# A change to a kernel

A Trainium2 kernel in raw Bass. Each change is traced through the code before it is run; then its result is given, and at the end why.

## The inputs

From the reference program:

~~~python
D_MODEL = 2048
BATCH = 1
SEQ = 256
DEPTH = 1
GRID_W = 64
MIX_WIDTH = D_MODEL
CONV_WIDTH = MIX_WIDTH // 2
NA_HEADS = 16
NA_HEAD_DIM = (MIX_WIDTH - CONV_WIDTH) // NA_HEADS
NA_WIDTH = NA_HEADS * NA_HEAD_DIM
CONV_KERNEL = 31
WIN_ROWS_MAX = 8
WIN_COLS = 16
D_FF = 4 * D_MODEL
IN_COLS = 2 * CONV_WIDTH + 3 * NA_WIDTH
RMS_EPS = 1e-6
LN_EPS = 1e-5
NEG_INF = -1e30
H_A = 8
DQK_A = 128
DV_A = 256
D_A = H_A * DV_A
QK_A = H_A * DQK_A
CHUNK = 64
CONV_K = 4
H_B = 16
D_NOPE = 128
D_ROPE = 64
D_HQK = D_NOPE + D_ROPE
D_VB = 128
D_B = H_B * D_VB
Q_LORA = 512
KV_LORA = 512
Q_BLOCK = 128
ROPE_THETA = 10000.0
EPS = 1e-6
NEG_INF_2 = -1e30
SPLIT_SIZES = (QK_A, QK_A, D_A, D_A, H_A, H_A, D_A, Q_LORA, KV_LORA, D_ROPE, D_B, D_MODEL, D_MODEL)
N_IN = sum(SPLIT_SIZES)
_drawn_inputs = setup_inputs
def setup_inputs(seed=0):
    out = dict(first_inputs(seed))
    for name, value in second_inputs(seed + 1).items():
        if name != "x":
            out[name + "_2"] = value
    return out
def setup_inputs(seed=0):
    import zlib
    import numpy as np
    out = dict(_drawn_inputs(seed))
    spreads = {}
    factors = {'b_dw': 4.26,
     'conv_ln_b': 7.153,
     'rpb': 8.0,
     'norm_g_2': 8.0,
     'mlstm_norm_g_2': 8.0,
     'q_lat_g_2': 8.0,
     'kv_lat_g_2': 8.0,
     'q_norm_g_2': 8.0,
     'k_norm_g_2': 8.0}
    for name, (base, spread) in spreads.items():
        noise = np.random.default_rng([zlib.crc32(name.encode()), seed]).standard_normal(out[name].shape)
        drawn = base * np.exp(spread * noise) if base else spread * noise
        out[name] = __import__('jax').numpy.asarray(drawn.astype(out[name].dtype))
    for name, factor in factors.items():
        out[name] = (out[name] * factor).astype(out[name].dtype)
    return out
~~~

## The kernel

This version passes the check below. Parts that the changes do not touch are left out, as marked.

~~~python
from contextlib import ExitStack
from dataclasses import dataclass
import numpy as np
import concourse.bass as bass
from concourse import mybir
F32 = mybir.dt.float32
F32R = mybir.dt.float32r
I16 = mybir.dt.int16
I32 = mybir.dt.int32
ALU = mybir.AluOpType
ACT = mybir.ActivationFunctionType
AX = mybir.AxisListType
P = 128
NB = 512
NEG = -1e30
RAW = 4
RING = 5
# ... lines 18 to 113 left out
        s.first, s.last, s.pair = u, u + s.kts // s.per - 1, i % 2
# ... lines 115 to 125 left out
        self.sem, self.base = (earlier.sem, earlier.base + base) if later else (earlier, base)
class Waits:
    def __init__(self, engine):
        self.engine, self.past = engine, {}
    def wait_ge(self, sem, value):
        if isinstance(sem, Later):
            sem, value = sem.sem, sem.base + value
        if value > self.past.get(sem.name, 0):
            self.engine.wait_ge(sem, value)
            self.past[sem.name] = value
class Chain:
    def __init__(self, sem):
        self.sem, self.n = sem, 0
# ... lines 139 to 142 left out
def two_blocks(nc, d, out):
    with ExitStack() as ctx:
        def sb(name, shape, dt=F32):
            return ctx.enter_context(nc.sbuf_tensor(name, shape, dt))
        def sem(name):
            return ctx.enter_context(nc.semaphore(name))
        raw = [sb(f"raw{i}", [P, 1024]) for i in range(RAW)]
        whi = [sb(f"whi{i}", [P, 1024], F32R) for i in range(RING)]
        wlo = [sb(f"wlo{i}", [P, 1024], F32R) for i in range(RING)]
        ta_hi, ta_lo = sb("ta_hi", [P, 16, 256], F32R), sb("ta_lo", [P, 16, 256], F32R)
# ... lines 153 to 161 left out
        gps = [[ctx.enter_context(nc.psum_tensor(f"g{p}{t}", [P, NB], F32)) for t in range(2)] for p in range(2)]
        KEY0, KEYS = (0, 96), 160
        sps = [ctx.enter_context(nc.psum_tensor(f"s{i}", [P, NB], F32)) for i in range(4)]
# ... lines 165 to 185 left out
        SG = [nat(b) for b in STG]
        ST = stripes()
        by = {s.name: s for s in ST}
        NU = ST[-1].last + 1
        unit_of = [s for s in ST for _ in range(s.first, s.last + 1)]
        total_slots = 2 * NU
        def E(name):
            return 2 * by[name].last + 1
        def mm_of(name):
            return by[name].last + 1
        def split_at(u, j=1):
            return 2 * u + j + 1 if u < 2 else u + 3
# ... lines 198 to 272 left out
        od = out.rearrange("(t p) n -> p t n", p=P)
# ... lines 274 to 302 left out
        d_out = sem("d_out")
        s_hi, s_lo, s_mm, half_mm = sem("w_hi"), sem("w_lo"), sem("mm_unit"), sem("half_mm")
# ... lines 305 to 323 left out
        ya_l, ln_b, ln_n, ln_y, yc_l, mx_b, mx_a, x_a, up_s, up_l = sems(
            "ya_l", "ln_b", "ln_n", "ln_y", "yc_l", "mx_b", "mx_a", "x_a", "up_s", "up_l")
# ... lines 326 to 366 left out
        out_a = Later(ln_b, 4)
# ... lines 368 to 370 left out
        def ready(q, st, kt, t):
            n, p = st.name, kt // 2
            if st.T == "A":
                a = 0 if st.weight == "w_in" else X1 if st.weight == "w_up" else X2
                if st.weight == "w_out_2":
                    q.wait_ge(yt_h, p + 1)
                    q.wait_ge(yt_l, p + 1)
                elif a:
                    q.wait_ge(x_h, a + 2 * NORM_AT[t, p // 2] + p % 2 + 1)
                    q.wait_ge(x_l, a + 2 * NORM_AT[t, p // 2] + p % 2 + 1)
                else:
                    q.wait_ge(x_h, kt + 1)
                    q.wait_ge(x_l, kt + 1)
            elif n[0:4] == "mixc":
                q.wait_ge(yc_h, p + 1)
                q.wait_ge(yc_l, p + 1)
            elif n[0:3] == "mix":
                q.wait_ge(ya_h, p - 3)
                q.wait_ge(ya_l, p - 3)
            elif n[0:4] == "down":
                q.wait_ge(up_h, 4 * int(n[4]) + p % 4 + 1)
                q.wait_ge(up_l, 4 * int(n[4]) + p % 4 + 1)
            elif n[0:2] == "ya":
                q.wait_ge(ml_h, p + 1)
                q.wait_ge(ml_l, p + 1)
            elif n[0:2] == "yb":
                q.wait_ge(ao_h, p + 1)
                q.wait_ge(ao_l, p + 1)
            else:
                q.wait_ge(lat_h, p - 3)
                q.wait_ge(lat_l, p - 3)
# ... lines 402 to 406 left out
        for n in range(4):
            emptied[f"mixp{n}"], emptied[f"mixc{n}"], emptied[f"mixq{n}"] = (mx_c, n + 1), (mx_b, n + 1), (mx_a, (1, 2, 5, 6)[n])
            emptied[f"qk2{n}"], emptied[f"va{n}"] = (qk2_e, n + 1), (va_e, n + 1)
# ... lines 410 to 413 left out
            emptied[f"out{n}"] = (out_a, 2 * n + 2)
# ... lines 415 to 427 left out
        B1, B2 = by["up00"].first, by["qk20"].first
        TAIL, HEAD = (B1 - 4, B2 - 4, NU - 4), (B1, B2)
# ... lines 430 to 433 left out
            return 2 * u + 1
        def slots_and_splits(late=0):
            behind = {b + m: n for b in HEAD for m, n in ((3, 1), (4, 4), (5, 2), (6, 2), (7, 2), (8, 2))}
            at = {}
            for v in range(NU):
# ... lines 439 to 450 stand in the diff
        def na_parts():
            t = [(NA0[i], "s", i) for i in range(16)] + [(NA0[i] + 4, "t", i) for i in range(16)]
            return sorted(t + [(NA0[i] + 6, "o", i) for i in range(16)])
        def at_parts():
            t = [(AT0[i], "s", i) for i in range(16)] + [(AT0[i] + 4, "t", i) for i in range(16)]
            return sorted(t + [(AT0[i] + 6, "o", i) for i in range(16)])
        use = [(E(f"a{k // 2}") + 6 + k % 2, "u", k) for k in range(4)]
# ... lines 458 to 466 left out
        OUT = (4, 0, 1, 2)
# ... lines 468 to 470 left out
        def pe(e):
            q = Waits(e)
            empty = {b: [] for b in range(4)}
            def bank(b, *until):
                for s, v in empty[b]:
                    q.wait_ge(s, v)
                empty[b] = list(until)
                return sps[b]
# ... lines 479 to 484 left out
            def dense(u, j, tiles=(0, 1)):
                st = unit_of[u]
                kt = st.t0 + (u - st.first) * st.per + j
                c = st.cols
                first, last = u == st.first and j == 0, u == st.last and j == st.per - 1
                if first and ST.index(st) >= 2:
                    q.wait_ge(*((mx_a, 3) if st.name == "up00" and tiles == (0,) else emptied[ST[ST.index(st) - 2].name]))
                if j == 0 or u < 2:
                    q.wait_ge(s_hi, split_at(u, j))
                    q.wait_ge(s_lo, split_at(u, j))
                for t in tiles:
# ... lines 496 to 502 stand in the diff
                        e.matmul(o, xh, wh, start=first, stop=False)
                        e.matmul(o, xh, wl, start=False, stop=False)
                        ins = e.matmul(o, xl, wh, start=False, stop=last)
                else:
                    o = gps[st.pair][0][0:c, 0:256]
                    e.matmul(o, wh, hi[:, kt, :], start=first, stop=False)
                    e.matmul(o, wl, hi[:, kt, :], start=False, stop=False)
                    ins = e.matmul(o, wh, lo[:, kt, :], start=False, stop=last)
                if j == st.per - 1 and 1 in tiles:
# ... lines 512 to 517 stand in the diff
                        yield E(f"a{n}") + 6 + pair
                        b = bank(TBK["u", 2 * n + pair], (u_c, 2 * n + pair + 1))
                        q.wait_ge(d_cst, 16)
                        q.wait_ge(u_d, n + 1)
                        turn(b, SG[1 + 2 * n], pair).then_inc(u_t, 1)
            def qk_side():
                for m, name in enumerate(("q0", "k0", "q1", "k1")):
                    for pair in range(2):
                        yield E(name) + 2 + pair
                        b = bank(TBK["qk", 2 * m + pair], (qk_c, 2 * m + pair + 1))
                        q.wait_ge(qk_e, m + 1)
                        turn(b, SG[m % 2], pair).then_inc(qk_t, 1)
            def na_side():
                for slot, part, i in na_parts():
                    yield slot
                    pr, it = i // 2, i % 2
                    if part == "s":
                        b = bank(0, (na_e, i + 1) if pr < 4 else (na_m, i + 1))
# ... lines 536 to 543 left out
                    elif part == "t":
                        b = bank(1, (na_tc, i + 1))
# ... lines 546 to 550 left out
                    else:
                        b = bank(1, (na_x, i + 1))
# ... lines 553 to 560 left out
            def ya_side():
                for n in range(2):
                    for pair in range(2):
                        yield YA0[n] + 2 * pair
                        b = bank(TBK["ya", 2 * n + pair], (ya_h, 2 * n + pair + 1), (ya_l, 2 * n + pair + 1))
                        q.wait_ge(na_x, 8 * (n + 1))
                        turn(b, SG[2 + n], pair).then_inc(ya_t, 1)
            def ln_side():
                for g in range(4):
                    yield LNS[g]
                    t, hf = g // 2, g % 2
                    b = bank(TBK["ln", g], (ln_b, g + 1))
# ... lines 573 to 576 left out
                for pair in range(4):
                    yield LNS[4 + pair]
                    b = bank(TBK["ln", 4 + pair], (ln_z, pair + 1))
                    q.wait_ge(ln_n, 1)
                    turn(b, LNN, pair).then_inc(ln2_t, 1)
            def norm_side(b, base):
                for t, c, slot in NORM_TURNS:
# ... lines 584 to 586 left out
                    for k in (2 * i, 2 * i + 1):
                        s = bank(k % 4, (x_h, base + k + 1), (x_l, base + k + 1))
# ... lines 589 to 592 left out
            def row_side():
                yield E("small") + 6
                b = bank(0, (sm_c, 1))
# ... lines 596 to 600 left out
                b = bank(1, (row_i, 1))
# ... lines 602 to 608 left out
                b = bank(0, (row_d, 1))
# ... lines 610 to 615 left out
            def ml_side():
                for n in range(4):
# ... lines 618 to 620 left out
                    for slot, part, h in sorted(parts):
                        yield slot
                        if part == "s":
                            f1 = bank(0, (ml_st, h + 1))
# ... lines 625 to 629 left out
                        else:
                            b1, b2 = bank(2, (ml_x, h + 1)), bank(3, (ml_x, h + 1))
# ... lines 632 to 638 left out
            def uqr_side():
                for hf in range(2):
                    for pair in range(2):
                        yield E(f"uqr{hf}") + (12, 16)[hf] + 2 * pair
                        b = bank(TBK["qr", 2 * hf + pair], (qr_c, 2 * hf + pair + 1))
                        q.wait_ge(qr_v, hf + 1)
                        turn(b, SG[3], pair).then_inc(qr_t.sem, 1)
            def uqn_side():
                for i in range(4):
                    for pair in range(2):
                        yield E(f"uqn{i // 2}{i % 2}") + 2 + 2 * pair
                        b = bank(TBK["uq", 2 * i + pair], (uq_c, 2 * i + pair + 1))
                        q.wait_ge(uq_e, i + 1)
                        turn(b, SG[i % 2], pair).then_inc(uq_t.sem, 1)
            def ukn_side():
                for i in range(4):
                    hf, n = i // 2, i % 2
                    for pair in range(2):
                        yield E(f"ukn{hf}{n}") + 8 + 2 * pair
                        b = bank(TBK["uk", 2 * i + pair], (uk_c, 2 * i + pair + 1))
                        q.wait_ge(uk_m, i + 1)
                        turn(b, SG[UK[i]], pair).then_inc(uk_t.sem, 1)
                    if n == 1:
                        for pair in range(2):
                            yield E(f"ukn{hf}1") + 13 + pair
                            b = bank(TBK["kr", 2 * hf + pair], (kr_c, 2 * hf + pair + 1))
                            q.wait_ge(kr_v, hf + 1)
                            turn(b, SG[4], pair).then_inc(kr_t.sem, 1)
            def at_side():
                for slot, part, i in at_parts():
                    yield slot
                    hf, h, ct = i // 8, i % 8, (i % 8) // 2
                    if part == "s":
                        b = bank(0, (at_m, i + 1))
# ... lines 673 to 682 left out
                    elif part == "t":
                        b = bank(1 + i % 2, (at_c, i + 1))
# ... lines 685 to 688 left out
                    else:
                        b = bank(1 + i % 2, (at_x, i + 1))
# ... lines 691 to 696 left out
            def y_side():
                for k in range(4, 8):
                    yield E(f"yb1{k // 2}") + (6 if k < 6 else 8) + k % 2
                    b = bank(2 + k % 2, (yt_h, k + 1), (yt_l, k + 1))
# ... lines 701 to 706 left out
            for n in (256, 256, 256, 256, 128):
                e.matmul(sps[3][:, 0:n], junk[:, 0:P], junk[:, 0:n], start=True, stop=True)
            for g in sides:
                g.upto(-1)
            u = 0
            while u < NU:
                if u in TAIL + HEAD:
# ... lines 714 to 719 stand in the diff
                    u += 4
                    continue
                for j in range(unit_of[u].per):
                    dense(u, j)
                    if unit_of[u].cols == NB or j == unit_of[u].per - 1:
# ... lines 725 to 730 stand in the diff
            q = Waits(e)
            own = Chain(act_own)
            junk_at = [None]
            def square_sum(src, into, s, value):
# ... lines 735 to 738 left out
            def copy_scaled(st, dst, r):
                for t in range(2):
                    ins = e.activation(dst[:, t], gps[st.pair][t][:, 0:dst.shape[2]], ACT.Copy, scale=r[:, t:t + 1])
                return ins
            def tanh_scaled(st, dst, r):
                for t in range(2):
                    ins = e.activation(dst[:, t], gps[st.pair][t][:, :], ACT.Tanh, scale=r[:, t:t + 1])
                return ins
            def two(b):
                return sps[b][:, :].rearrange("p (k n) -> p k n", k=2)
# ... lines 749 to 752 left out
            def split(u):
                n = size(u)
                q.wait_ge(d_raw[u % RAW], 16 * (u // RAW + 1))
                if u >= RING:
                    q.wait_ge(s_mm, u - RING + 1)
                e.activation(whi[u % RING][:, 0:n], raw[u % RAW][:, 0:n], ACT.Copy).then_inc(s_hi, 1)
            def split_half(u, j):
                q.wait_ge(*((d_half[u], 16) if j == 0 else (d_raw[u], 16)))
                e.activation(whi[u][:, j * NB:(j + 1) * NB], raw[u][:, j * NB:(j + 1) * NB], ACT.Copy).then_inc(s_hi, 1)
            def x_side():
                for kt in range(16):
# ... lines 764 to 767 left out
                    e.activation(ta_hi[:, kt, :], XT[:, kt, :], ACT.Copy, scale=vec("pre_mix_g", kt)).then_inc(x_h, 1)
# ... lines 769 to 775 left out
            def glu_side():
                for n in range(2):
                    yield E(f"gate{n}") + 8 * (n == 0)
                    q.wait_ge(s_mm, mm_of(f"gate{n}"))
                    q.wait_ge(r_half, 1)
                    tanh_scaled(by[f"gate{n}"], SG[2 * n], r0h).then_inc(gate_t, 1)
                    yield E(f"a{n}")
                    q.wait_ge(s_mm, mm_of(f"a{n}"))
                    copy_scaled(by[f"a{n}"], SG[2 * n + 1], r0h).then_inc(a_c, 1)
# ... lines 785 to 798 left out
            def qk_side():
                for m, name in enumerate(("q0", "k0", "q1", "k1")):
                    yield E(name)
                    q.wait_ge(s_mm, mm_of(name))
# ... lines 803 to 807 left out
                    copy_scaled(by[name], SG[m % 2], RS["r0"][1]).then_inc(qk_e, 1)
# ... lines 809 to 815 left out
            def v_side():
                for n in range(2):
                    yield E(f"v{n}")
                    q.wait_ge(s_mm, mm_of(f"v{n}"))
                    q.wait_ge(rs_out, RSI["r0"])
                    copy_scaled(by[f"v{n}"], V1[:, :, n * 512:(n + 1) * 512], RS["r0"][1]).then_inc(v_e, 1)
            def na_side():
                parts = [(NA0[i], "e", i) for i in range(16)] + [(NA0[i] + 4, "c", i) for i in range(16)]
                for slot, part, i in sorted(parts + [(NA0[i] + 6, "x", i) for i in range(16)]):
                    yield slot
                    pr, it, k = i // 2, i % 2, i % 4
                    if part == "e":
                        s3 = two_heads(sps[0]) if pr < 4 else na_p[k]
# ... lines 829 to 833 left out
                    elif part == "c":
# ... lines 835 to 837 left out
                        e.activation(na_tb[i % 2], sps[1][:, :], ACT.Copy).then_inc(na_tc, 1)
# ... lines 839 to 856 left out
            def ln_side():
                for g in range(4):
# ... lines 859 to 862 left out
                    e.activation(LNN[:, t, hf * 512:(hf + 1) * 512], sps[b][:, :], ACT.Copy).then_inc(ln_c, 1)
# ... lines 864 to 884 left out
            def mix_side():
                for n in range(4):
                    yield E(f"mixp{n}")
                    q.wait_ge(s_mm, mm_of(f"mixp{n}"))
# ... lines 889 to 895 left out
                    copy_scaled_one(by[f"mixp{n}"], MP[n]).then_inc(mx_c, 1)
# ... lines 897 to 901 left out
            def norm_side(b, base, last, added, squared, ss_of, gname, ss):
# ... lines 903 to 912 left out
                for i, (t, c, slot) in enumerate(NORM_TURNS):
# ... lines 914 to 918 left out
                    q.wait_ge(s_mm, mm_of("v1") if base == X1 else mm_of("up71"))
                    for k in (2 * i, 2 * i + 1):
                        q.wait_ge(x_t, base - X1 + k + 1)
                        for m in range(2):
                            kt = 4 * c + 2 * (k % 2) + m
                            ins = e.activation(ta_hi[:, kt, t * P:(t + 1) * P], sps[k % 4][:, m * P:(m + 1) * P], ACT.Copy,
# ... lines 925 to 930 left out
            def copy_scaled_one(st, dst):
                for t in range(2):
                    ins = e.activation(dst[:, t], gps[st.pair][t][:, :], ACT.Copy)
                return ins
            def up_side():
                for i in range(16):
                    st = by[f"up{i // 2}{i % 2}"]
                    yield E(st.name)
                    q.wait_ge(s_mm, st.last + 1)
# ... lines 940 to 942 left out
                    elif i == 2:
                        q.wait_ge(mx_b, 4)
                    elif i == 3:
# ... lines 946 to 948 left out
                    for t in range(2):
                        ins = e.activation(SG[i % 4][:, t], gps[st.pair][t][:, :], ACT.Relu, scale=RS["x1"][1][:, t:t + 1])
# ... lines 951 to 954 left out
                    q.wait_ge(s_mm, mm_of("mixc3" if c == 0 else "mixq3" if c == 1 else f"down{c - 2}3"))
# ... lines 956 to 958 left out
            def down_side():
                for n in range(4):
                    yield E(f"down0{n}")
                    q.wait_ge(s_mm, mm_of(f"down0{n}"))
                    q.wait_ge(x_a, 8)
                    copy_scaled_one(by[f"down0{n}"], FN[:, :, n * 512:(n + 1) * 512]).then_inc(dn_c, 1)
# ... lines 965 to 975 left out
            def qk2_side():
                for n in range(4):
                    st, b = by[f"qk2{n}"], (0, 2, 3, 0)[n]
                    yield E(st.name)
                    q.wait_ge(s_mm, st.last + 1)
# ... lines 981 to 983 left out
            def pre_side():
                for n in range(4):
                    for pair in range(2):
                        yield E(f"qk2{n}") + 12 + 2 * pair
                        k = 2 * n + pair
                        q.wait_ge(d_turn, 64 * CBN["qk2", n] + 64)
                        q.wait_ge(x_a, 16)
                        if k >= 2:
                            q.wait_ge(qk2_r, k - 1)
                        for h in range(2):
                            ins = e.activation(PRE_W[k % 2][:, h, :, 3:259], turned(CBM["qk2", n][1])[:, h, 2 * pair:2 * pair + 2],
# ... lines 995 to 1001 stand in the diff
            def row_side():
                yield E("small")
                q.wait_ge(s_mm, mm_of("small"))
                q.wait_ge(w_cut, 32)
                e.activation(STG[1][0:80, 0:256], gps[by["small"].pair][0][0:80, 0:256], ACT.Copy).then_inc(sm_e, 1)
# ... lines 1007 to 1009 left out
                for t in range(2):
                    ins = e.activation(SM[:, t], sps[0][:, 80 * t:80 * t + 80], ACT.Copy, scale=RS["x2"][1][:, t:t + 1])
# ... lines 1012 to 1024 left out
            def va_side():
                for n in range(4):
                    st = by[f"va{n}"]
                    yield E(st.name)
                    q.wait_ge(s_mm, st.last + 1)
                    q.wait_ge(rs_out, RSI["x2"])
                    q.wait_ge(x_a, 16)
                    for t in range(2):
                        ins = e.activation(V2[:, t, 2 * n:2 * n + 2, 0:256],
                                           gps[st.pair][t][:, :].rearrange("p (h n) -> p h n", h=2), ACT.Copy,
                                           scale=RS["x2"][1][:, t:t + 1])
                    ins.then_inc(va_e.sem, 1)
            def oz_side():
                for n in range(4):
                    yield E(f"oa{n}")
                    q.wait_ge(s_mm, mm_of(f"oa{n}"))
# ... lines 1041 to 1045 left out
                    tanh_scaled(by[f"oa{n}"], SG[3], r2h).then_inc(oa_t.sem, 1)
                    yield E(f"za{n}")
                    q.wait_ge(s_mm, mm_of(f"za{n}"))
# ... lines 1049 to 1051 left out
                    elif n >= 2:
                        q.wait_ge(w_join, join_of(("ml", n - 2)))
                    tanh_scaled(by[f"za{n}"], SG[n % 2], r2h)
                    copy_scaled(by[f"za{n}"], SG[2], r2h).then_inc(za_e.sem, 1)
            def ml_side():
                for n in range(4):
# ... lines 1058 to 1061 left out
                    for slot, part, h in sorted(parts):
# ... lines 1063 to 1071 left out
                        elif part == "q":
# ... lines 1073 to 1075 left out
                            for t in range(2):
                                square_sum(sps[2 + t][:, 0:256], ml_ss[h % 2][:, t:t + 1], ml_q, 2 * h + t + 1)
                        else:
                            k = 2 * n + h
                            q.wait_ge(w_join, join_of(("ml", n)))
                            q.wait_ge(s_mm, mm_of("down73"))
                            turn_hi_g(tb_hi, 4 * n + 2 * h, chunks(CBM["ml", n][2], h), "mlstm_g", 4 * n + 2 * h).then_inc(ml_h, 1)
            def ga_side():
                for n in range(4):
                    yield E(f"ga{n}")
                    q.wait_ge(s_mm, mm_of(f"ga{n}"))
# ... lines 1087 to 1090 left out
                    tanh_scaled(by[f"ga{n}"], SG[2 + n % 2], r2h).then_inc(ga_t.sem, 1)
            def lat_side():
                for w, name in enumerate(("cq", "ckv")):
                    yield E(name)
                    q.wait_ge(s_mm, mm_of(name))
                    q.wait_ge(w_join, join_of(("ml", 2 + w)))
                    copy_scaled(by[name], SG[w], RS["x2"][1]).then_inc(lat_e, 1)
# ... lines 1098 to 1102 left out
                    q.wait_ge(s_mm, mm_of("ya3"))
# ... lines 1104 to 1106 left out
            def zb_side():
                for n in range(4):
                    yield E(f"zb{n}")
                    q.wait_ge(s_mm, mm_of(f"zb{n}"))
# ... lines 1111 to 1120 left out
                    copy_scaled(by[f"zb{n}"], SG[1], r2h).then_inc(zb_e.sem, 1)
            def gb_side():
                for n in range(4):
                    yield E(f"gb{n}")
                    q.wait_ge(s_mm, mm_of(f"gb{n}"))
                    q.wait_ge(zb_c, 2 * (n // 2) + 2)
                    tanh_scaled(by[f"gb{n}"], SG[GB[n]], r2h).then_inc(gb_t.sem, 1)
            def uqr_side():
                for hf in range(2):
                    yield E(f"uqr{hf}")
                    q.wait_ge(s_mm, mm_of(f"uqr{hf}"))
# ... lines 1132 to 1136 left out
                    copy_scaled(by[f"uqr{hf}"], SG[2], RS["lat0"][1]).then_inc(qr_e, 1)
# ... lines 1138 to 1146 left out
            def uqn_side():
                for i in range(4):
                    st = by[f"uqn{i // 2}{i % 2}"]
                    yield E(st.name)
                    q.wait_ge(s_mm, st.last + 1)
# ... lines 1152 to 1164 left out
            def ukn_side():
                for i in range(4):
# ... lines 1167 to 1169 left out
                    q.wait_ge(s_mm, st.last + 1)
# ... lines 1171 to 1193 left out
            def uv_side():
                for i in range(4):
                    st = by[f"uv{i // 2}{i % 2}"]
                    yield E(st.name)
                    q.wait_ge(s_mm, st.last + 1)
# ... lines 1199 to 1204 left out
            def at_side():
                parts = [(AT0[i], "e", i) for i in range(16)] + [(AT0[i] + 4, "c", i) for i in range(16)]
                for slot, part, i in sorted(parts):
# ... lines 1208 to 1216 left out
                    else:
# ... lines 1218 to 1220 left out
                        e.activation(at_tb[i % 3], sps[1 + i % 2][:, 0:384], ACT.Copy).then_inc(at_c.sem, 1)
            def ao_side():
                for n in range(4):
                    yield AO0[n] + AO_T[n][2]
                    q.wait_ge(w_join, join_of(("ao", n)))
                    q.wait_ge(s_mm, mm_of("ya3" if n < 2 else "uv11"))
# ... lines 1227 to 1229 left out
            def y_side():
                for n in range(2):
# ... lines 1232 to 1239 left out
                    q.wait_ge(s_mm, mm_of("gb3"))
                    for pair in range(2):
                        kt = 4 * n + 2 * pair
                        e.activation(ta_hi[:, kt:kt + 2, :], chunks(CBM["yt", n][2], pair), ACT.Copy, scale=0.5).then_inc(
                            yt_h.sem, 1)
                for k in range(4, 8):
                    yield E(f"yb1{k // 2}") + (6 if k < 6 else 8) + k % 2
                    q.wait_ge(yt_t, k - 3)
                    e.activation(ta_hi[:, 2 * k:2 * k + 2, :], two(2 + k % 2), ACT.Copy, scale=0.5).then_inc(yt_h.sem, 1)
# ... lines 1249 to 1267 left out
        def dve(e):
# ... lines 1269 to 1272 left out
            def low_half(u, j):
                r, h, l = (b[u][:, j * NB:(j + 1) * NB] for b in (raw, whi, wlo))
                q.wait_ge(s_hi, split_at(u, j))
                e.tensor_tensor(l, r, h.bitcast(F32), ALU.subtract).then_inc(s_lo, 1)
            def low(u):
                n = size(u)
                r, h, l = raw[u % RAW][:, 0:n], whi[u % RING][:, 0:n], wlo[u % RING][:, 0:n]
                q.wait_ge(s_hi, split_at(u))
                if u >= RING:
                    q.wait_ge(s_mm, u - RING + 1)
                e.tensor_tensor(l, r, h.bitcast(F32), ALU.subtract).then_inc(s_lo, 1)
# ... lines 1284 to 1304 left out
            def x_side():
                for kt in range(16):
# ... lines 1307 to 1309 left out
                    e.scalar_tensor_tensor(ta_lo[:, kt, :], XT[:, kt, :], vec("pre_mix_g", kt),
                                           ta_hi[:, kt, :].bitcast(F32), ALU.mult, ALU.subtract).then_inc(x_l, 1)
# ... lines 1312 to 1377 left out
            def ln_side():
                for g in range(4):
# ... lines 1380 to 1382 left out
                    e.bn_stats(ln6[t][:, 6 * hf:6 * hf + 6], sps[TBK["ln", g]][:, :]).then_inc(ln_b, 1)
# ... lines 1384 to 1417 left out
            def norm_side(b, base, last, added, squared, halves, names, ss_of, gname, ss, gained):
                def finish(t, m):
                    n, k = last[m], len(last) * t + m
                    if t == 0:
                        q.wait_ge(half_mm, halves + m + 1)
                    else:
                        q.wait_ge(s_mm, by[names[0] + str(n)].last + 1)
# ... lines 1425 to 1428 left out
                    add_psum(by[names[0] + str(n)], n, (t,)).then_inc(added[0], 1)
# ... lines 1430 to 1496 left out
            def mix_side():
                for n in range(4):
                    st = by[f"mixc{n}"]
                    yield E(st.name)
                    q.wait_ge(s_mm, st.last + 1)
                    q.wait_ge(mx_c, n + 1)
                    q.wait_ge(yc_l, 4)
                    for t in range(2):
                        ins = e.tensor_tensor(FN[:, t, n * 512:(n + 1) * 512], MP[n][:, t], gps[st.pair][t][:, :], ALU.add)
                    ins.then_inc(mx_b, 1)
                gained = [0]
                for n in range(2):
                    st = by[f"mixq{n}"]
                    yield E(st.name)
                    q.wait_ge(s_mm, st.last + 1)
# ... lines 1512 to 1519 left out
            def up_side():
                for i in range(16):
                    st = by[f"up{i // 2}{i % 2}"]
# ... lines 1523 to 1540 left out
            def down_side():
                gained = [0]
                for c in range(1, 8):
                    for n in range(4 if c < 7 else 3):
                        st = by[f"down{c}{n}"]
                        yield E(st.name)
                        q.wait_ge(s_mm, st.last + 1)
# ... lines 1548 to 1595 left out
            def qk2_side():
# ... lines 1597 to 1601 left out
                for n in range(4):
                    yield E(f"qk2{n}") + 1
                    q.wait_ge(qk2_e, n + 1)
                    q.wait_ge(d_turn, 64 * CBN["qk2", n])
                    cut_words(("qk2", n), flat[(0, 2, 3, 0)[n]])
# ... lines 1607 to 1613 stand in the diff
                        q.wait_ge(v2one, 1)
                        q.wait_ge(x_sq, 24)
                        q.wait_ge(d_x2s, 64)
                        for m in range(4):
                            for k in range(2):
                                w, src, o = vec("conv_w", (ct + k) * 4 + m), pre[:, k, m:m + 256], QK2[:, ct + k, :]
                                if m == 0:
                                    ins = e.tensor_scalar(o, src, w, None, ALU.mult)
                                else:
                                    q.wait_ge(qk2_v, 8 * p + 2 * m - 1 + k)
# ... lines 1624 to 1630 stand in the diff
                        e.scalar_tensor_tensor(o2, PRE[p % 2][:, :, 3:259], 1.0, o2, ALU.add, ALU.mult).then_inc(qk2_r, 1)
            def row_side():
                li, fp, ab, lf, F, u, M, en, one = ROWS
                gb = vec("gb", 0, 2, 8)
                yield E("small") + 8
# ... lines 1636 to 1650 left out
                e.tensor_scalar(li, sps[1][0:8, 0:256], gb[:, 0:1], None, ALU.add)
                e.tensor_scalar(fp, sps[1][0:8, 256:512], gb[:, 1:2], None, ALU.add).then_inc(row_i, 1)
# ... lines 1653 to 1663 left out
                e.tensor_copy(uN, sps[0][:, 0:16])
                e.tensor_copy(eN, sps[0][:, 16:32]).then_inc(row_d, 1)
# ... lines 1666 to 1673 left out
            def ml_side():
                mk = CST[:, C_MASKT:C_MASKT + P].unsqueeze(1).to_broadcast([P, 2, P])
                for n in range(4):
# ... lines 1677 to 1681 left out
                    for slot, part, h in sorted(parts):
# ... lines 1683 to 1693 left out
                        elif part == "s":
# ... lines 1695 to 1698 left out
                            e.scalar_tensor_tensor(ML_S[i], sps[0][:, 0:384], float(P ** -0.5) * 0.25, ML_E[i], ALU.mult,
                                                   ALU.mult).then_inc(ml_st, 1)
                        elif part == "x":
                            q.wait_ge(ml_q, 2 * h + 2)
                            q.wait_ge(row_d, 1)
                            for t in range(2):
                                a = own.then(e.tensor_scalar(t1[:, t:t + 1], sps[2 + t][:, 256:257], -1.0,
                                                             eN[:, 8 * t + h:8 * t + h + 1], ALU.mult, ALU.max))
                            q.wait_ge(dve_own, a)
                            for t in range(2):
                                a = own.then(e.tensor_tensor(dn[:, t:t + 1], sps[2 + t][:, 256:257], t1[:, t:t + 1], ALU.max))
# ... lines 1710 to 1714 left out
                        elif part == "y":
# ... lines 1716 to 1719 left out
                            for t in range(2):
                                o = SG[n % 2][:, t, c0:c0 + 256]
                                ins = e.scalar_tensor_tensor(o, sps[2 + t][:, 0:256], sc[:, t:t + 1], o, ALU.mult, ALU.mult)
                            ins.then_inc(ml_x, 1)
                        elif part == "u":
# ... lines 1725 to 1728 left out
                        elif part == "v":
# ... lines 1730 to 1737 left out
            def ya2_side():
                for n in range(4):
                    st, b = by[f"ya{n}"], SG[2 + n % 2]
                    yield E(st.name)
                    q.wait_ge(s_mm, st.last + 1)
# ... lines 1743 to 1861 left out
            def at_side():
                parts = [(AT0[i], "m", i) for i in range(16)] + [(AT0[i], "r", i) for i in range(16)]
                for slot, part, i in sorted(parts + [(AT0[i] + 6, "x", i) for i in range(16)]):
# ... lines 1865 to 1867 left out
                    if part == "m":
# ... lines 1869 to 1873 left out
                        e.tensor_tensor(pb, sps[0][:, 0:384], CST[:, C_MASK:C_MASK + 384], ALU.add).then_inc(at_m.sem, 1)
# ... lines 1875 to 1880 left out
                    elif part == "r":
# ... lines 1882 to 1885 left out
                    else:
# ... lines 1887 to 1890 left out
                        for t in range(2):
                            o = ZB[n % 2][:, t, c:c + P]
                            ins = e.scalar_tensor_tensor(o, sps[1 + i % 2][:, t * P:(t + 1) * P], at_rc[k][:, t:t + 1], o, ALU.mult,
                                                         ALU.mult)
                        ins.then_inc(at_x, 1)
            def ao_side():
                for n in range(4):
# ... lines 1898 to 1901 left out
                    elif n == 1:
# ... lines 1903 to 1917 left out
            def y_side():
                for part in range(2):
                    for n in range(4):
                        st, k = by[f"yb{part}{n}"], 4 * part + n
                        g, y = SG[k % 2], (YS if part else SG[2:4] * 2)[n]
                        yield E(st.name)
                        q.wait_ge(s_mm, st.last + 1)
                        q.wait_ge(d_lg[k % 2], 16 * (k // 2 + 1))
                        for t in range(2):
                            ins = e.scalar_tensor_tensor(g[:, t], g[:, t], 1.0, gps[st.pair][t][:, :], ALU.add, ALU.mult)
# ... lines 1928 to 1937 left out
            def yl_side():
                for k in range(8):
# ... lines 1940 to 1945 left out
                    e.scalar_tensor_tensor(ta_lo[:, 2 * k:2 * k + 2, :], src, 0.5, ta_hi[:, 2 * k:2 * k + 2, :].bitcast(F32),
                                           ALU.mult, ALU.subtract).then_inc(yt_l.sem, 1)
            def out_side():
                for n in range(4):
                    st, x = by[f"out{n}"], SG[OUT[n]]
                    for t in range(2):
# ... lines 1952 to 1965 stand in the diff
                                       lat_side(), zb_side(), at_side(), uqr_side(), uqn_side(), ukn_side(), ao_side(),
                                       y_side(), yt_side(), yl_side(), out_side())]
            for slot, units in slots_and_splits(1):
                for g in sides:
                    g.upto(slot)
# ... lines 1971 to 2033 left out
        def sync(e):
            q = Waits(e)
            def load(u):
                s, n = unit_of[u], size(u)
                if u >= RAW:
                    q.wait_ge(s_hi, split_at(u - RAW))
                    q.wait_ge(s_lo, split_at(u - RAW))
                w = d[s.weight]
                src = w[u - s.first] if s.name == "small" else w[s.n, s.kfirst + u - s.first]
                e.dma_start(raw[u % RAW][:, 0:n], src).then_inc(d_raw[u % RAW], 16)
            def load_half(u, j):
                e.dma_start(raw[u][:, j * NB:(j + 1) * NB], d["w_in"][unit_of[u].n, u, :, j * NB:(j + 1) * NB]).then_inc(
# ... lines 2046 to 2063 left out
            def turn_side():
                for job, j in CBN.items():
# ... lines 2066 to 2068 left out
                    elif name == "qk2":
                        yield E(f"qk2{n}") + 4
                    elif name == "ml":
                        yield ML0[2 * n + 1] + ML_T[0]
                    elif name == "lat":
                        yield E(("cq", "ckv")[n]) + 4
                        q.wait_ge(lat_q, 2 * n + 2)
                    elif name == "ao":
# ... lines 2077 to 2101 left out
            def y_side():
                for k in range(6):
                    part, n = k // 4, k % 4
                    yield 2 * by[f"yb{part}{n}"].first - 1
# ... lines 2106 to 2115 left out
                    elif k in (4, 5):
# ... lines 2117 to 2135 left out
            def out_side():
                after = ((ao_l, 8), (yb_s, 7), (yb_s, 8), (w_cut, cut(("yt", 0))))
                for n in range(4):
                    yield 2 * by[f"out{n}"].first - 1
                    q.wait_ge(d_x2s, 64)
                    q.wait_ge(*after[n])
                    e.dma_start(SG[OUT[n]], kept("x2s", n)).then_inc(d_lx[n], 16)
# ... lines 2143 to 2151 stand in the diff
                    load_xt(p)
                yield 0
                e.dma_start(CST[:, :], d["cst"]).then_inc(d_cst, 16)
                e.dma_start(POS[:, :], d["pos"]).then_inc(d_pos, 16)
                for c in range(4):
# ... lines 2157 to 2169 left out
            for slot, units in slots_and_splits():
                for g in sides:
                    g.upto(slot)
                for u in units:
                    if u + RAW < NU:
# ... lines 2175 to 2181 stand in the diff
            sync(eng)
        @block.scalar
        def _(eng):
            act(eng)
        @block.vector
# ... lines 2187 to 2282 left out
~~~

## The check

Each version is built for the chip and then run in the instruction-level simulator with its race detector on. The run must end, and the outputs must be finite and agree with the reference within bounds. A version can fail by a data race, a semaphore race, a deadlock, NaN or inf, wrong values, a read of memory that it has not written, or a refusal by the build. The simulator fills memory that was never written with NaN and refuses most reads of bytes that still belong to an earlier tile.

## Change 1, to the kernel above

~~~diff
--- before.py
+++ after.py
@@ -439,12 +439,15 @@
                 slot = 2 * v - 9 if v < RING else done_slot(v - RING)
                 at.setdefault(slot + late * behind.get(v, 0), []).append(v)
             return [(slot, at.get(slot, [])) for slot in range(-9, total_slots)]
+        def out3_half(m):
+            return (gps[by["out3"].pair][1], sps[0])[m][:, 0:256]
         LN = E("v1") + 2
         NA0 = [E("v0") - 4 + 6 * i for i in range(8)] + [E("v1") + (-4, 0, 12, 16, 20, 24, 28, 32)[i] for i in range(8)]
         YA0 = [NA0[7] + 8, NA0[15] + 8]
         LNS = [LN, LN, LN + 1, LN + 1, LN + 4, LN + 4, LN + 6, LN + 6]
         ML0 = [E(f"za{h // 2}") + 2 + 8 * (h % 2) for h in range(8)]
         AT0 = [E("uv01") - 6 + 4 * i for i in range(8)] + [E("uv11") - 6 + 4 * i for i in range(8)]
+        PRE0 = (24, 14, 14, 14)
         AO0 = [AT0[4 * i + 3] + 8 for i in range(4)]
         ML_T = (6, 12, 13)
         AO_T = ((-1, 1, 9), (-1, 1, 16), (1, 3, 17), (-1, 2, 10))
@@ -496,7 +499,15 @@
                     ready(q, st, kt, t)
                 hi, lo = (ta_hi, ta_lo) if st.T == "A" else (tb_hi, tb_lo)
                 wh, wl = whi[u % RING][:, j * c:(j + 1) * c], wlo[u % RING][:, j * c:(j + 1) * c]
-                if c == NB:
+                if st.name == "out3" and 1 in tiles:
+                    if first:
+                        bank(0)
+                    for t, o, n in ((0, gps[st.pair][0][:, :], slice(0, 512)), (1, out3_half(0), slice(0, 256)), (1, out3_half(1), slice(256, 512))):
+                        xh, xl = hi[:, kt, t * P:(t + 1) * P], lo[:, kt, t * P:(t + 1) * P]
+                        e.matmul(o, xh, wh[:, n], start=first, stop=False)
+                        e.matmul(o, xh, wl[:, n], start=False, stop=False)
+                        ins = e.matmul(o, xl, wh[:, n], start=False, stop=False)
+                elif c == NB:
                     for t in tiles:
                         o = gps[st.pair][t][:, 0:c]
                         xh, xl = hi[:, kt, t * P:(t + 1) * P], lo[:, kt, t * P:(t + 1) * P]
@@ -512,6 +523,19 @@
                     ins.then_inc(s_mm, 1)
                 elif last and tiles == (0,):
                     ins.then_inc(half_mm, 1)
+            def dense_last(u, j, m):
+                st = unit_of[u]
+                kt, c = st.t0 + (u - st.first) * st.per + j, slice(j * NB + 256 * m, j * NB + 256 * m + 256)
+                if j == 0:
+                    q.wait_ge(s_hi, split_at(u, j))
+                    q.wait_ge(s_lo, split_at(u, j))
+                ready(q, st, kt, 1)
+                o, wh, wl = out3_half(m), whi[u % RING][:, c], wlo[u % RING][:, c]
+                e.matmul(o, ta_hi[:, kt, P:256], wh, start=False, stop=False)
+                e.matmul(o, ta_hi[:, kt, P:256], wl, start=False, stop=False)
+                ins = e.matmul(o, ta_lo[:, kt, P:256], wh, start=False, stop=u == NU - 1 and j == 1)
+                if u == NU - 1 and j == 1:
+                    ins.then_inc(half_mm if m == 0 else s_mm, 1)
             def u_side():
                 for n in range(2):
                     for pair in range(2):
@@ -714,6 +738,8 @@
                     for t in range(2):
                         for i in range(4):
                             for j in range(2):
+                                if u == NU - 4 and t == 1:
+                                    continue
                                 dense(u + i, j, (t,))
                                 for g in sides:
                                     g.upto(2 * u + 4 * t + i - (j == 0) / 2)
@@ -725,6 +751,9 @@
                         for g in sides:
                             g.upto(2 * u + (j > 0))
                 u += 1
+            for m in range(2):
+                for i in range(8):
+                    dense_last(NU - 4 + i // 2, i % 2, m)
             for g in sides:
                 g.upto(END)
         def act(e):
@@ -995,7 +1024,7 @@
                                                ACT.Copy)
                         ins.then_inc(qk2_p, 1)
                     for pair in range(2):
-                        yield E(f"qk2{n}") + 17 + 3 * pair
+                        yield E(f"qk2{n}") + PRE0[n] + 6 + 3 * pair
                         k, ct = 2 * n + pair, 4 * n + 2 * pair
                         q.wait_ge(qk2_v, 8 * k + 8)
                         e.activation(PRE[k % 2][:, :, 3:259], QK2[:, ct:ct + 2, :], ACT.Tanh, scale=0.5).then_inc(qk2_th, 1)
@@ -1607,7 +1636,7 @@
             def pre_side():
                 for n in range(4):
                     for pair in range(2):
-                        yield E(f"qk2{n}") + 14 + 3 * pair
+                        yield E(f"qk2{n}") + PRE0[n] + 3 * pair
                         p, ct = 2 * n + pair, 4 * n + 2 * pair
                         pre = PRE[p % 2]
                         q.wait_ge(qk2_p, p + 1)
@@ -1624,7 +1653,7 @@
                                     ins = e.scalar_tensor_tensor(o, src, w, o, ALU.mult, ALU.add)
                                 ins.then_inc(qk2_v, 1)
                     for pair in range(2):
-                        yield E(f"qk2{n}") + 18 + 3 * pair
+                        yield E(f"qk2{n}") + PRE0[n] + 7 + 3 * pair
                         p, ct = 2 * n + pair, 4 * n + 2 * pair
                         o2 = QK2[:, ct:ct + 2, :]
                         q.wait_ge(qk2_th, p + 1)
@@ -1952,14 +1981,18 @@
                         if n < 3:
                             yield E(st.name)
                             q.wait_ge(s_mm, st.last + 1)
+                        elif t == 0:
+                            yield E(st.name) - 4
+                            q.wait_ge(half_mm, 4)
                         else:
-                            yield E(st.name) - 4 + 4 * t
-                            if t == 0:
-                                q.wait_ge(half_mm, 4)
-                            else:
-                                q.wait_ge(s_mm, NU)
+                            break
                         q.wait_ge(d_lx[n], 16)
                         e.tensor_tensor(x[:, t], x[:, t], gps[st.pair][t][:, :], ALU.add).then_inc(out_a.sem, 1)
+                yield E("out3")
+                for m in range(2):
+                    q.wait_ge(*((half_mm, 5), (s_mm, NU - 3))[m])
+                    xm = SG[OUT[3]][:, 1, 256 * m:256 * m + 256]
+                    e.tensor_tensor(xm, xm, out3_half(m), ALU.add).then_inc(out_a.sem, 1)
             own.then(e.memset(junk[:, 0:257], 0.0))
             sides = [Side(g) for g in (x_side(), glu_side(), na_side(), ya_side(), conv_side(), ln_side(), mix_side(), up_side(),
                                        down_side(), rope_side(), qk2_side(), pre_side(), row_side(), oz_side(), ml_side(), ya2_side(),
@@ -2143,9 +2176,16 @@
             def store_side():
                 for n in range(4):
                     for t in range(2):
-                        yield E(f"out{n}") if n < 3 else E("out3") - 4 + 4 * t
+                        if n == 3 and t == 1:
+                            break
+                        yield E(f"out{n}") if n < 3 else E("out3") - 4
                         q.wait_ge(out_a, 2 * n + t + 1)
                         e.dma_start(od[:, t, n * 512:(n + 1) * 512], SG[OUT[n]][:, t]).then_inc(d_out, 16)
+                yield E("out3")
+                q.wait_ge(out_a, 8)
+                e.dma_start(od[:, 1, 1536:1792], SG[OUT[3]][:, 1, 0:256]).then_inc(d_out, 16)
+                q.wait_ge(out_a, 9)
+                e.dma_start(od[:, 1, 1792:2048], SG[OUT[3]][:, 1, 256:512]).then_inc(d_out, 16)
             def x_side():
                 for p in range(4, 8):
                     yield 2 * p - 17
@@ -2175,7 +2215,7 @@
                         load(u + RAW)
             for g in sides:
                 g.upto(END)
-            q.wait_ge(d_out, 128)
+            q.wait_ge(d_out, 144)
         block = ctx.enter_context(nc.Block())
         @block.sync
         def _(eng):
~~~

### Trace

1. Hunks in order.
- `out3_half(m)` names `gps[pair][1][:, 0:256]` or `sps[0][:, 0:256]`. `PRE0 = (24, 14, 14, 14)` is added.
- `dense` gets an `out3` branch that writes three PSUM regions and calls `bank(0)`. `dense_last` is new and increments `half_mm` or `s_mm`.
- The TAIL loop skips t=1 for `NU - 4`. Sixteen `dense_last` calls follow the main loop.
- Three yields of the two `pre_side` generators move (ACT tanh, DVE convolution, DVE multiply).
- DVE `out_side` splits the last add in two. The SP `store_side` splits the last store in two, and the final wait goes from 128 to 144.

2. How is `out3` computed now? The weight is w_out_2 with 16 k-tiles, two per unit, so `out3` has eight units, NU-8 to NU-1. Units NU-8 to NU-5 go through `dense(u, j)` with tiles (0, 1), which is the new branch. Tile 0 writes `gps[pair][0]` over 512 columns. Tile 1 writes columns 0:256 into `gps[pair][1]` and columns 256:512 into `sps[0]`. At u = NU-8, j = 0, `start=first` is true for each region's first matmul only. The three regions are in three banks, so no start clears another group's bits. Units NU-4 to NU-1 at t=0 have `1 in tiles` false, take `elif c == NB`, and end with `stop=last`.

3. Does `dense_last` cover the rest exactly once? i = 0..7 gives u = NU-4 + i//2 and j = i%2, so kt = 8..15. For m=0 the slice is j\*512 + 0..256, and for m=1 it is j\*512 + 256..512. Together with kt 0..7 from step 2 this is complete. The three products (hi·hi, hi·lo, lo·hi) match the other branch. `start=False` is right because the bits were set by the first units. The stop falls on u == NU-1, j == 1 of each m. Operand shapes are a [128,128] stationary, a [128,256] moving and a [128,256] output, within one bank.

4. Are the weights still in place for the second pass? Four consecutive units sit in four distinct slots of RING = 5, and no unit NU or later is split. Every tile-1 matmul also comes after its `s_hi`/`s_lo` waits, and `ready(q, st, kt, 1)` repeats the activation waits.

5. `s_mm` counts. Units 0 to NU-5 give NU-4. The skipped t=1 pass removes four increments, and `dense_last` m=1 adds one, so the final value is NU-3. The DVE waits for `(s_mm, NU - 3)`. Does anyone need more? `split(NU-1)` and `low(NU-1)` wait for NU-1-5+1 = NU-5, reachable from unit NU-6. `mm_of("out2")` is NU-8. No printed line waits above NU-3. Some code is left out, but no other consumer of `out3` is printed.

6. `half_mm` counts. The old wait for the tile-0 half was 4, and that increment is unchanged. `dense_last` m=0 adds the fifth. Both come from TensorE, whose matmuls complete in program order by the Trainium skill's page "TensorE: Matmul & The Clock Gate", so value 5 means that half is finished.

7. Is `sps[0]` free at NU-8? `bank(0)` waits on everything listed by the last user. In printed order that is `at_side` "s", with `(at_m, i + 1)` attached to the DVE instruction that reads `sps[0][:, 0:384]`. Those slots end at E("uv11")+22, before the `out` stripes. `y_side` uses `bank(2 + k % 2)`. No printed side asks for bank 0 afterwards, so nothing overwrites the partial sum during `out3`.

8. `gps[pair][1]` is covered by `emptied["out1"]` = (out_a, 4), which is the DVE's read of out1 t=1. The wait is on `first and ST.index(st) >= 2`, ahead of the new branch.

9. PSUM collisions? The page "PSUM — Partial Sum Buffer" says two engines may not be in one bank and quadrant together. During the DVE add of t=0 (`gps[pair][0]`), TensorE writes `gps[pair][1]` and then `sps[0]`. During the DVE add of m=0 (`gps[pair][1]`), TensorE writes only `sps[0]`. The m=1 add follows the last matmul. All three are disjoint, which is what the third bank buys.

10. DVE `out_side`: n=0..2 give six increments, n=3 t=0 the seventh, then `break` leaves the loop at t=1. m=0 and m=1 give 8 and 9. `d_lx[3]` was waited for at t=0 and covers all of SG[2]. The add reads one PSUM input and one SBUF input, which is legal. Stores wait for 7, 8, 9 in order, with the slices 1536:1792 and 1792:2048 matching `0:256` and `256:512`. `d_out` totals 6+1+2 = 9 DMAs, and 9\*16 = 144.

11. Skipping the t=1 pass also skips its `g.upto` calls. The highest PE side slot printed is near E("yb13")+9, four `out` stripes before NU. `g.upto(END)` still runs after. No side work is stranded behind `dense_last`.

12. Now the `PRE0` shift, with E0 = E("qk20"), E1 = E0+20, E2 = E0+36, from eight units per stripe and two of `small` after `qk20`. ACT for n=0: copies at 12 and 14, tanh at 30 and 33. DVE: convolutions at 24 and 27, multiplies at 31 and 34. The next ACT copies (k=2, 3) ask for slots 32 and 34, and k=2 stands behind slot 33 in the generator. Does anything wait in a ring?

13. ACT k=3 at 34 needs `qk2_r` ≥ 2, which is the DVE multiply at 34. That multiply needs `qk2_th` 2, the ACT tanh issued just before. To reach 34 the DVE issues lows through slot 33. Splits fall on odd absolute slots here, so they are at E0+32 at the latest, already issued by ACT. The DVE's `cut_words` for n=2 at E2+1 = 37 needs `qk2_e` 3, from ACT at 36. The body of `cut_words` is left out, so a reuse wait on `qk2_p` 4 there cannot be checked. The printed wait before it is only `d_turn`, for turns already issued. No ring appears in the printed lines.

14. After that, DVE convolutions p=2, 3 run at 34 and 37 and need `qk2_p` 3, 4 from ACT at 33 and 34. Tanh k=2 at 40 needs convolution 2, and the multiply is at 41. For n=2 the copy k=4 at E0+48 needs `qk2_r` 3, issued at 41. The last trip, n=3, keeps the order copy, convolution, tanh, multiply. PRE is protected by the same semaphores, and no wait value changed. Yields that step back (33 to 32) rely on `Side`, whose lines are left out. A plain "run until the slot is passed" would accept them.

15. Weighing: counts, bank choice, start flags and the slices all agree. The riskiest new access is the first write to `sps[0]` by `out3`, closed by `bank(0)` with `(at_m, i + 1)`. What remains open is a hidden wait around the delayed copies of `qk2`, which could only give a hang. The forecast is that the version passes.

Verdict before the run: it passes the check (chance of passing: 87 in 100).

### Result

The version passed the check. It also gave the right result on a Trainium2 chip.

## Why change 1 passed

A near version failed with a data race:

~~~text
PsumBankConflict: PSUM bank conflict (core 0): DVE READ(g01) and the earlier PE WRITE(g01) both use PSUM bank 1, partitions 0-31, and nothing orders them: the earlier instruction is PE instruction #9475 and engine DVE is only synchronized with PE instructions through #9471.
Prior Instruction I-22012 :  PE Matmult out=[dt.float32@g01_set+256:[[512, 128], [1, 256]]] in=[dt.float32r@whi0_set+768:[[1024, 128], [1, 256]], dt.float32r@ta_hi_set+2432:[[4096, 128], [1, 128]]] start_tensor_calc=False stop_tensor_calc=False tile_size=(128, 128) tile_position=(0, 0) 
[cut]
~~~

From that version to this one:

~~~diff
--- before.py
+++ after.py
@@ -440,4 +440,6 @@
                 at.setdefault(slot + late * behind.get(v, 0), []).append(v)
             return [(slot, at.get(slot, [])) for slot in range(-9, total_slots)]
+        def out3_half(m):
+            return (gps[by["out3"].pair][1], sps[0])[m][:, 0:256]
         LN = E("v1") + 2
         NA0 = [E("v0") - 4 + 6 * i for i in range(8)] + [E("v1") + (-4, 0, 12, 16, 20, 24, 28, 32)[i] for i in range(8)]
@@ -498,5 +500,13 @@
                 hi, lo = (ta_hi, ta_lo) if st.T == "A" else (tb_hi, tb_lo)
                 wh, wl = whi[u % RING][:, j * c:(j + 1) * c], wlo[u % RING][:, j * c:(j + 1) * c]
-                if c == NB:
+                if st.name == "out3" and 1 in tiles:
+                    if first:
+                        bank(0)
+                    for t, o, n in ((0, gps[st.pair][0][:, :], slice(0, 512)), (1, out3_half(0), slice(0, 256)), (1, out3_half(1), slice(256, 512))):
+                        xh, xl = hi[:, kt, t * P:(t + 1) * P], lo[:, kt, t * P:(t + 1) * P]
+                        e.matmul(o, xh, wh[:, n], start=first, stop=False)
+                        e.matmul(o, xh, wl[:, n], start=False, stop=False)
+                        ins = e.matmul(o, xl, wh[:, n], start=False, stop=False)
+                elif c == NB:
                     for t in tiles:
                         o = gps[st.pair][t][:, 0:c]
@@ -521,8 +531,8 @@
                     q.wait_ge(s_lo, split_at(u, j))
                 ready(q, st, kt, 1)
-                o, wh, wl = gps[st.pair][1][:, 256 * m:256 * m + 256], whi[u % RING][:, c], wlo[u % RING][:, c]
+                o, wh, wl = out3_half(m), whi[u % RING][:, c], wlo[u % RING][:, c]
                 e.matmul(o, ta_hi[:, kt, P:256], wh, start=False, stop=False)
                 e.matmul(o, ta_hi[:, kt, P:256], wl, start=False, stop=False)
-                ins = e.matmul(o, ta_lo[:, kt, P:256], wh, start=False, stop=u == NU - 1 and j == 1 and m == 1)
+                ins = e.matmul(o, ta_lo[:, kt, P:256], wh, start=False, stop=u == NU - 1 and j == 1)
                 if u == NU - 1 and j == 1:
                     ins.then_inc(half_mm if m == 0 else s_mm, 1)
@@ -1982,6 +1992,6 @@
                 for m in range(2):
                     q.wait_ge(*((half_mm, 5), (s_mm, NU - 3))[m])
-                    xm, c = SG[OUT[3]][:, 1, 256 * m:256 * m + 256], slice(256 * m, 256 * m + 256)
-                    e.tensor_tensor(xm, xm, gps[by["out3"].pair][1][:, c], ALU.add).then_inc(out_a.sem, 1)
+                    xm = SG[OUT[3]][:, 1, 256 * m:256 * m + 256]
+                    e.tensor_tensor(xm, xm, out3_half(m), ALU.add).then_inc(out_a.sem, 1)
             own.then(e.memset(junk[:, 0:257], 0.0))
             sides = [Side(g) for g in (x_side(), glu_side(), na_side(), ya_side(), conv_side(), ln_side(), mix_side(), up_side(),
~~~

The easiest place to break is the overlap of the DVE's first half add with TensorE's second half matmuls.

`dense_last` finishes m=0 and increments `half_mm` to 5. The DVE's `q.wait_ge(*((half_mm, 5), (s_mm, NU - 3))[m])` then releases the read of half 0, while TensorE is issuing the eight m=1 calls with no wait between. Only placement separates them: `return (gps[by["out3"].pair][1], sps[0])[m][:, 0:256]` puts the halves in two PSUM banks.

The near version wrote `gps[st.pair][1][:, 256 * m:256 * m + 256]`, so both halves shared a bank. Its message names this: the PE write to `g01_set+256` is the m=1 half, and the DVE is synchronized with PE only through #9471, before #9475. The columns are disjoint. The rule is by bank and quadrant, stated both by the message and by the Trainium skill's PSUM page.

The move is made whole by further changes, among them: the `out3` branch of `dense` also sends the early columns 256:512 to `out3_half(1)`, and `bank(0)` waits for that bank's last user. The wait of the last add is the same in both versions: the `s_mm` total is NU-4+1 = NU-3.

The trace in hindsight. Step 9 decided it: during the m=0 add TensorE "writes only `sps[0]`", exactly the pair that the near version's message reports in one bank.

Recounted: eight `dense_last` calls per half, `s_mm` NU-3, `out_a` 9, `d_out` 9\*16 = 144, `pre_side` slots 24/27, 30/33, 31/34 for n=0.

Step 7 rested on the left-out stripe order and the `TBK` table, which also picks banks. Steps 13 and 14 rested on the left-out `cut_words` and `Side`. The pass settles for the simulator that bank 0 was free and that the delayed `qk2` work forms no ring; the chip's right result is separate evidence.

To carry over. When a consumer is released after half of a PSUM result while TensorE goes on with the other half, check that the halves lie in different banks (or quadrants), since disjoint columns of one bank still conflict, and that earlier partial sums go to the same new place.
